# A change to a kernel

A Trainium2 kernel in raw Bass. Each change is traced through the code before it is run; then its result is given, and at the end why.

## The inputs

From the reference program:

~~~python
D_MODEL = 1024
BATCH = 1
SEQ = 256
DEPTH = 2
CHUNK = 64
Q_BLOCK = 128
N_A_LAYERS = DEPTH // 2
N_B_LAYERS = DEPTH - N_A_LAYERS
CONV_WIDTH = 31
D_FF = 4 * D_MODEL
N_HEADS = 8
QK_NOPE_DIM = 128
QK_ROPE_DIM = 64
QK_HEAD_DIM = QK_NOPE_DIM + QK_ROPE_DIM
V_HEAD_DIM = 128
Q_LORA_RANK = 384
KV_LORA_RANK = 256
ROPE_BASE = 10000.0
RMS_EPS = 1e-6
LN_EPS = 1e-5
HEAD_DIM = 64
ROPE_DIM = HEAD_DIM // 4
ROPE_THETA = 500000.0
N_FOX_HEADS = 8
N_DSA_HEADS = 8
N_MOBA_HEADS = D_MODEL // HEAD_DIM
DSA_KV_RANK = 128
DSA_NOPE_DIM = HEAD_DIM - ROPE_DIM
DSA_V_DIM = HEAD_DIM
N_IDX_HEADS = 4
IDX_DIM = 64
DSA_TOPK_MAX = 256
MOBA_BLOCK = 256
MOBA_TOPB_MAX = 3
D_FF_2 = 2816
CONV_WIDTH_2 = 3
MOBA_Q_CHUNK = 16
EPS = 1e-6
N_EVEN = (DEPTH + 1) // 2
N_ODD = DEPTH // 2
FOX_WIDTH = N_FOX_HEADS * HEAD_DIM
DSA_WIDTH = N_DSA_HEADS * HEAD_DIM
EVEN_IN_DIM = sum(EVEN_SIZES)
ODD_IN_DIM = 3 * N_MOBA_HEADS * HEAD_DIM
_drawn_inputs = setup_inputs
def setup_inputs(seed=0):
    out = dict(first_inputs(seed))
    for name, value in second_inputs(seed + 1).items():
        if name != "x":
            out[name + "_2"] = value
    return out
def setup_inputs(seed=0):
    import zlib
    import numpy as np
    out = dict(_drawn_inputs(seed))
    spreads = {}
    factors = {'conv_b_pw1': 2.865,
     'conv_ln_b': 2.749,
     'mla_q_norm_g': 3.315,
     'attn_norm_2': 8.0,
     'ffn_norm_2': 8.0,
     'final_norm_2': 2.91,
     'b_fox_f_2': 5.232,
     'g_ckv_2': 8.0,
     'w_uk_2': 2.951,
     'conv_b_2': 8.0}
    for name, (base, spread) in spreads.items():
        noise = np.random.default_rng([zlib.crc32(name.encode()), seed]).standard_normal(out[name].shape)
        drawn = base * np.exp(spread * noise) if base else spread * noise
        out[name] = __import__('jax').numpy.asarray(drawn.astype(out[name].dtype))
    for name, factor in factors.items():
        out[name] = (out[name] * factor).astype(out[name].dtype)
    return out
~~~

## The kernel

This version passes the check below. Parts that the changes do not touch are left out, as marked.

~~~python
from contextlib import ExitStack
import numpy as np
import concourse.bass as bass
from concourse import mybir
P = 128
D = 1024
T = 256
DC = D // P
TT = T // P
D_FF = 4096
FC = D_FF // P
D_FF2 = 2816
# ... lines 13 to 21 left out
NOPE, ROPE = 128, 64
Q_RANK, KV_RANK = 384, 256
MOBA_HEADS = 16
HD = 64
ROPE2 = 16
IDX_HEADS = 4
TOPK = T // 4
CHUNK = 64
UNIT = 4096
HALF = UNIT // 2
SW = 256.0
SX = 4.0
SF = 1.0
INV = 1.0 / (SW * SX)
INVF = 1.0 / (SW * SF)
RMS_EPS = 1e-6
# ... lines 38 to 49 left out
STREAM = [("pw1", 4), ("pw2", 2), ("ff1_0", 8), ("ff2_0", 8), ("kv", 1), ("dq", 1), ("ukv", 1), ("uq", 2),
          ("wo", 2), ("ff1_1", 8), ("ff2_1", 8), ("even", 6), ("oute", 2), ("up_0", 11), ("down_0", 8),
          ("odd", 6), ("outo", 2), ("up_1", 11), ("down_1", 8)]
FIRST = {}
UNITS = 0
for _name, _n in STREAM:
# ... lines 56 to 62 stand in the diff
WHOLE, DOWN = (0, HALF), (0, DOWN_HALF)
def span_of(g):
    for layer in range(2):
        first = 2 * FIRST[f"down_{layer}"]
        if first <= g < first + 2 * dict(STREAM)[f"down_{layer}"]:
            return DOWN_HALF * (g % 2), DOWN_HALF
    return HALF * (g % 2), USED.get(g, HALF)
# ... lines 70 to 73 left out
FOX_PAIRS = HEADS // 2
QUARTER = HALF // 4
SPREAD = (1, 2 * FIRST["uq"] + 5, 2)
def spread(step, last):
# ... lines 78 to 85 stand in the diff
           ("final", DC), ("g_ckv", 1), ("taps2_0", TAPS2 * GC), ("taps2_1", TAPS2 * GC), ("b_cv_0", GC),
           ("b_cv_1", GC), ("b_fox", HEADS), ("w_uk2", 4 * P), ("w_uv2", HEADS * HD)]
VCOL = {}
VCOLS = 0
for _name, _n in VECTORS:
    VCOL[_name] = VCOLS
    VCOLS += _n
CONSTANTS = [("ident", P), ("ones", P), ("shares", P), ("rms_eps", 1), ("input_eps", 1), ("ln_eps", 1), ("mla_mask", SPAN),
             ("causal", SPAN), ("swap", P), ("swap2", P), ("cos", T), ("sin", T), ("upto", TT * T), ("pick", FOX_PAIRS), ("freq2", 1), ("sign2", 1)]
CCOL = {}
CCOLS = 0
for _name, _n in CONSTANTS:
    CCOL[_name] = CCOLS
    CCOLS += _n
NORMS = [("mix_pre_0", DC), ("mix_post_0", DC), ("ffn_pre_0", DC), ("ffn_post_0", DC), ("mix_pre_1", DC),
         ("kv_norm", KV_RANK // P), ("q_norm", Q_RANK // P), ("mix_post_1", DC), ("ffn_pre_1", DC),
         ("ffn_post_1", DC), ("attn_0", DC), ("g_ckv", 1), ("ffn2_0", DC), ("attn_1", DC), ("ffn2_1", DC),
         ("final", DC)]
NORM_AT = {}
NORM_CHUNKS = dict(NORMS)
for _i, (_name, _n) in enumerate(NORMS):
    NORM_AT[_name] = _i
def _starts(names):
    at, found = 0, {}
    for name in names:
# ... lines 111 to 116 stand in the diff
POSTS = ("mix_post_0", "ffn_post_0", "mix_post_1", "ffn_post_1")
SCALE_AT = _starts(["kv_norm", "q_norm", "g_ckv"])
SQUARE_AT = _starts(["mix_pre_0", "ffn_pre_0", "mix_pre_1", "kv_norm", "q_norm", "ffn_pre_1", "attn_0", "g_ckv", "ffn2_0",
                     "attn_1", "ffn2_1"])
BY_TOKEN = (*POSTS, "final")
ADDED_AT = {_name: (DC - 1) * _i for _i, _name in enumerate(BY_TOKEN)}
# ... lines 123 to 125 left out
SPLIT_AT = _starts(["mix_pre_0", "layer_norm", "ffn_pre_0", "mix_pre_1", "kv_norm", "q_norm", "ffn_pre_1", "attn_0",
                    "ffn2_0", "attn_1", "ffn2_1"])
def constants():
    c = np.zeros((P, CCOLS), np.float32)
    def put(name, value):
        value = np.asarray(value, np.float32)
        c[:value.shape[0], CCOL[name]:CCOL[name] + value.shape[1]] = value
# ... lines 133 to 143 left out
    swap = np.zeros((P, P))
# ... lines 145 to 168 left out
def conformer_mla_fox_dsa_moba_kernel(nc, w_stream, vec_dram, band_dram, const_dram, x_dram, pos_dram, out_dram):
    with ExitStack() as ctx:
        def sb(name, shape, dt=F32):
            return ctx.enter_context(nc.sbuf_tensor(name, shape, dt))
        def sem(name):
            return ctx.enter_context(nc.semaphore(name))
        staged = sb("staged", [P, 2, UNIT])
        w_hi = sb("w_hi", [P, 2, UNIT], F16)
        w_lo = sb("w_lo", [P, 2, UNIT], F16)
        vec = sb("vec", [P, VCOLS])
# ... lines 179 to 181 left out
        sq = sb("sq", [P, DC, T])
        xn = sb("xn", [P, DC, T])
        x_hi = sb("x_hi", [P, DC, T], F16)
        x_lo = sb("x_lo", [P, DC, T], F16)
        f_hi = sb("f_hi", [P, FC, T], F16)
        f_lo = sb("f_lo", [P, FC, T], F16)
        qT = sb("qT", [P, 12, T])
        kT = sb("kT", [P, 9, T])
        val = f_lo[:, FC // 2:, :].rearrange("p c t -> p (c t)").bitcast(F32).rearrange("p (t d) -> p t d", t=TT)
        stat = sb("stat", [P, 5, T])
        tmp = sb("tmp", [P, 4, T])
# ... lines 193 to 210 left out
        LATE_SCALE = stat[:, 2, :]
# ... lines 212 to 224 left out
        ps = ctx.enter_context(nc.psum_tensor("ps", [P, 8, 512], F32))
        STAT = ps[:, 7, 0:T]
        TOKEN_SUMS = ps[:, 6:8, 0]
        TOKEN_SCALE = ps[:, 5, 0:T]
        def v(name, i=0, n=1):
            return vec[:, VCOL[name] + i:VCOL[name] + i + n]
        def k(name, n=None):
            n = n or dict(CONSTANTS)[name]
            return cst[:, CCOL[name]:CCOL[name] + n]
# ... lines 234 to 236 left out
        landed = [[sem(f"landed_{i}_{e}") for e in range(2)] for i in range(2)]
        hi_split = sem("hi_split")
        lo_split = sem("lo_split")
        squared = sem("squared")
# ... lines 241 to 260 left out
        summed = sem("summed")
        inverted = sem("inverted")
        rooted = sem("rooted")
        scaled = sem("scaled")
        gains_scaled = sem("gains_scaled")
# ... lines 266 to 269 left out
        x_hi_ready = sem("x_hi_ready")
        x_lo_ready = sem("x_lo_ready")
# ... lines 272 to 275 left out
        product = {n: sem(f"{n}_product") for n, _ in STREAM}
        drained = {n: sem(f"{n}_drained") for n, _ in STREAM if n not in h_ready}
# ... lines 278 to 318 left out
        dots_relu = sem("dots_relu")
        dots_added = sem("dots_added")
        A = {s: sem(f"heads_{s}") for s in ("scores", "peak", "exp", "inv", "norm", "turn", "probsT", "out", "o_hi", "o_lo")}
        BEFORE = {"mla": (0, 0, 0), "even": (HEADS, HEADS, DC), "moba": (HEADS + DC, HEADS + 2 * DC, 2 * DC)}
# ... lines 323 to 330 stand in the diff
                    (qT[:, 8 + hd // 2, P * t:P * t + P], rope_keys[:, hd % 2, 0:n])]
        def mla_out(hd):
            return ps[:, (7, 3)[hd % 2], 0:T]
        MLA_SCALE = float(NOPE + ROPE) ** -0.5
        MLA_STEPS = HEADS + OUT_LAG + 1
        def pair_tile(p):
            return qT[:, 2 * p:2 * p + 2, :] if p < 6 else kT[:, 2 * (p - 6):2 * (p - 6) + 2, :]
# ... lines 338 to 355 left out
            return n if n < 3 else (n - 3) % 2
        ROPES = [(kT, 8), (qT, 8), (qT, 9), (qT, 10), (qT, 11)]
        ROPE_AT = {"mla": 0, "even": 5, "odd": 11}
# ... lines 359 to 364 stand in the diff
        block = ctx.enter_context(nc.Block())
        @block.sync
        def _(sp):
            for e in range(2):
                half = slice(DC // 2 * e, DC // 2 * e + DC // 2)
                sp.dma_start(h[:, half, :], x_dram[:, half, :]).then_inc((x_loaded, x_loaded_2)[e], 16)
                if not e:
                    small = VCOL["w_uk2"]
                    sp.dma_start(vec[:, 0:small], vec_dram[:, 0:small]).then_inc(gains_loaded, 16)
            for e in range(2):
                output = slice(D * e, D * e + D)
                sp.dma_start(staged[:, 0, output], w_stream[0, :, output]).then_inc((landed_early, landed[0][0])[e], 16)
            early = CCOL["mla_mask"]
            sp.dma_start(cst[:, 0:early], const_dram[:, 0:early]).then_inc(loaded, 16)
            sp.dma_start(staged[:, 0, HALF:], w_stream[0, :, HALF:]).then_inc(landed[0][1], 16)
            def load(u, s, e):
                at = slice(HALF * e, HALF * e + HALF)
                sp.dma_start(staged[:, s:s + 1, at], w_stream[bass.ds(u, 1), :, at].rearrange("u p n -> p u n")).then_inc(
# ... lines 383 to 413 left out
            def stream(first, end, columns):
                def unit(i, u, whole=False):
                    for e in range(2):
                        if not whole:
                            sp.wait_ge(lo_split, i * 4 + (2 * u - 3 + e))
                        elif e == 0:
                            sp.wait_ge(lo_split, 2 * u - 2)
                        at = slice(columns // 2 * e, columns // 2 * e + columns // 2)
                        sp.dma_start(staged[:, u % 2:u % 2 + 1, at],
                                     w_stream[bass.ds(i * 2 + u, 1), :, at].rearrange("u p n -> p u n")).then_inc(
                            landed[u % 2][e], 16)
# ... lines 425 to 445 left out
        def _(pe):
            def weights(s, o, n):
                return w_hi[:, s, o:o + n], w_lo[:, s, o:o + n]
            def features(out, s, o, kc, xh, xl, fresh=None):
                for c in range(kc):
                    if fresh:
                        fresh(c)
                    wh, wl = weights(s, o + P * c, P)
                    pe.matmul(out, wh, xh[:, c, :], start=(c == 0), stop=False)
                    pe.matmul(out, wh, xl[:, c, :], start=False, stop=False)
                    last = pe.matmul(out, wl, xh[:, c, :], start=False, stop=(c == kc - 1))
                return last
            def part(name, s, first, end, kc, xh, xl, c):
                for j in range(first, end):
                    out = ps[:, j, 0:T]
                    wh, wl = weights(s, (j * kc + c) * P, P)
# ... lines 462 to 466 left out
            def together(name, n, xh, xl, norm, squares=True):
                arrived(2 * FIRST[name] + (n - 1) // 2)
                for c in range(DC):
                    if squares and c:
                        add_square(norm, c - 1)
                    pe.wait_ge(x_hi_ready, SPLIT_AT[norm] + c + 1)
                    for j in range(n):
                        wh, wl = weights(FIRST[name] % 2, (j * DC + c) * P, P)
                        pe.matmul(ps[:, j, 0:T], wh, xh[:, c, :], start=(c == 0), stop=False)
                        pe.matmul(ps[:, j, 0:T], wl, xh[:, c, :], start=False, stop=False)
                    pe.wait_ge(x_lo_ready, SPLIT_AT[norm] + c + 1)
                    for j in range(n):
                        wh, wl = weights(FIRST[name] % 2, (j * DC + c) * P, P)
                        last = pe.matmul(ps[:, j, 0:T], wh, xl[:, c, :], start=False, stop=(c == DC - 1))
                        if c == DC - 1:
                            last.then_inc(product[name], 1)
            def rows(out, s, o, n, kc, xh, xl, t, fresh=None):
                for c in range(kc):
                    if fresh:
                        fresh(c)
                    wh, wl = weights(s, o + n * c, n)
# ... lines 488 to 492 left out
            def bank(name, n):
# ... lines 494 to 496 left out
            def arrived(g):
                pe.wait_ge(lo_split, g + 1)
# ... lines 499 to 536 left out
            def add_square(name, c):
                if c == 0:
                    pe.wait_ge(rooted, NORM_AT[name])
                pe.wait_ge(squared, SQUARE_AT[name] + c + 1)
                last = pe.matmul(STAT, k("ones"), sq[:, c, :], start=(c == 0), stop=(c == DC - 1))
                if c == DC - 1:
                    last.then_inc(summed, 1)
# ... lines 544 to 555 left out
            def columns(name):
                pe.wait_ge(inverted, NORM_AT[name] + 1)
                for t in range(TT):
                    last = pe.transpose(ps[:, 7, P * t:P * t + P], LATE_SCALE[:, P * t:P * t + P], k("ident"))
                last.then_inc(col_turned, 1)
            def linear(name, per_unit, xh, xl, fresh=None, done=0):
                u0 = FIRST[name]
                n = 0
                for u in range(u0, u0 + dict(STREAM)[name]):
                    for j in range(per_unit):
                        if n >= done:
                            if j in (0, (per_unit + 1) // 2) or n == done:
                                arrived(2 * u + (j >= (per_unit + 1) // 2))
                            features(ps[:, bank(name, n), 0:T], u % 2, j * DC * P, DC, xh, xl,
                                     fresh if n == 0 else None).then_inc(product[name], 1)
                        n += 1
            def swap(i):
                b, c = ROPES[i]
                if i >= 2:
                    pe.wait_ge(turned, i - 1)
                pe.matmul(ps[:, 4 + i % 2, 0:T], k("swap"), b[:, c, :], start=True, stop=True).then_inc(swapped, 1)
# ... lines 577 to 698 left out
            def second_gate(first, end):
                if first == 0:
                    pe.wait_ge(lo_split, 1)
                for c in range(first, end):
                    wh, wl = weights(u0 % 2, (DC + c) * P, P)
# ... lines 704 to 792 left out
            def mlp(layer):
                one, two = f"ff1_{layer}", f"ff2_{layer}"
                u0 = FIRST[one]
                def hidden_chunk(i, n):
                    s, j = n // 4, n % 4
                    if j % 2 == 0:
                        pe.wait_ge(lo_split, i * 4 + (2 * (u0 + s) + j // 2 + 1))
                    wait_from(pe, drained[one], i * 8 + (n + 1 - RING))
                    features(ps[:, n % RING, 0:T], (u0 + s) % 2, j * DC * P, DC, x_hi, x_lo).then_inc(product[one], 1)
# ... lines 802 to 809 left out
                pe.sem_inc(drained[two], 2)
                u0 = FIRST[two]
                with pe.Fori(0, dict(STREAM)[two] // 2) as i:
                    for s in range(2):
                        pe.wait_ge(lo_split, i * 4 + (2 * (u0 + s) + 2))
                        pe.wait_ge(drained[two], i * 2 + (s + 1))
                        features(ps[:, s, 0:T], (u0 + s) % 2, 0, FC, f_hi, f_lo,
                                 None if s else hidden(f_lo_ready[layer], FC)).then_inc(product[two], 1)
                sums(f"ffn_post_{layer}")
# ... lines 819 to 849 stand in the diff
                    b = bank("ukv", n)
                    for c in range(2):
                        o = HALF + D * c + 512 * half
                        wh, wl = weights(u % 2, o, 512)
                        xh, xl = (y[:, 8 + c, P * t:P * t + P] for y in (f_hi, f_lo))
                        pe.matmul(ps[:, b, :], xh, wh, start=(c == 0), stop=False)
                        pe.matmul(ps[:, b, :], xh, wl, start=False, stop=False)
                        last = pe.matmul(ps[:, b, :], xl, wh, start=False, stop=(c == 1))
                    last.then_inc(product["ukv"], 1)
                    n += 1
            u = FIRST["uq"]
            pe.wait_ge(x_lo_ready, SPLIT_AT["q_norm"] + Q_RANK // P)
            for j in range(12):
                if j in (0, 5, 10):
                    arrived(2 * u + (0, 1, 2)[(0, 5, 10).index(j)])
                if j < RING:
                    pe.wait_ge(drained["ukv"], 12 - RING + j + 1)
                b = bank("uq", j)
# ... lines 868 to 873 stand in the diff
                if j == 9:
                    pe.wait_ge(turned, 5)
                    pe.wait_ge(drained["uq"], 6)
                    attention(0, 2)
            attention(2, 3)
            pe.wait_ge(drained["uq"], 12)
            attention(3, behind="wo")
            linear("wo", 4, x_hi, x_lo, done=2)
# ... lines 882 to 888 left out
            def chunk(n, j, at, first=0, end=DC):
# ... lines 890 to 893 left out
                for c in range(first, end):
                    wh, wl = weights(u % 2, at + P * c, P)
# ... lines 896 to 900 left out
            def fox_values(t, first, end):
# ... lines 902 to 904 left out
                for c in range(first, end):
                    if c % (DC // 2) == 0:
                        arrived(2 * u + c // (DC // 2))
                    wh, wl = weights(u % 2, 512 * c, 512)
# ... lines 909 to 1035 left out
            def glu_mlp(layer):
                up, down = f"up_{layer}", f"down_{layer}"
                u0, units = FIRST[up], dict(STREAM)[up]
                def both_first():
                    arrived(2 * u0)
                    for c in range(DC):
                        pe.wait_ge(x_lo_ready, SPLIT_AT[f"ffn2_{layer}"] + c + 1)
                        for e in range(2):
                            wh, wl = weights(u0 % 2, (e * DC + c) * P, P)
# ... lines 1045 to 1051 left out
                def unit(i, s):
                    for j in range(2):
                        if isinstance(i, int) and i == s == j == 0:
                            both_first()
                            continue
                        pe.wait_ge(lo_split, i * 4 + (2 * (u0 + s) + j + 1))
                        n = 2 * s + j
                        sl = (u0 + s) % 2
                        wait_from(pe, drained[up], i * 4 + (n - 1))
                        features(ps[:, j, 0:T], sl, 2 * j * DC * P, DC, *g_in).then_inc(product[up], 1)
                        wait_from(pe, u_drained[layer], i * 4 + (n - 3))
                        features(ps[:, 2 + n, 0:T], sl, (2 * j + 1) * DC * P, DC, *g_in).then_inc(u_product[layer], 1)
# ... lines 1064 to 1089 left out
            def values(half, t, fresh=None):
                n, u = odd_values_at(half, t), u0 + ODD_VALUES[half]
                arrived(2 * u + 1)
                if n >= 3:
                    pe.wait_ge(drained["odd"], n - 1)
                rows(ps[:, odd_bank(n), :], u % 2, 0, 512, DC, x_hi, x_lo, t, fresh).then_inc(product["odd"], 1)
            def pair_product(p, which, first, end):
# ... lines 1097 to 1102 left out
                for c in range(first, end):
                    wh, wl = weights(u % 2, ((2 * (p % 2) + which) * DC + c) * P, P)
# ... lines 1105 to 1157 left out
            pe.wait_ge(rooted, NORM_AT["final"])
# ... lines 1159 to 1164 left out
            pe.wait_ge(last_squared, BY_TOKEN.index("final") + 1)
            for t in range(TT):
                last = pe.matmul(ps[:, 6 + t, 0:1], sq[:, DC - 1, P * t:P * t + P], k("ones", 1), start=False, stop=True)
            last.then_inc(summed, 1)
# ... lines 1169 to 1174 left out
        def _(act):
            def hi(g, s, at, n=HALF, o=None):
                o = HALF * (g % 2) if o is None else o
                act.wait_ge(landed[s][g % 2], at)
                act.activation(w_hi[:, s, o:o + n], staged[:, s, o:o + n], ACT.Copy, scale=SW).then_inc(hi_split, 1)
            def split(g):
# ... lines 1181 to 1186 stand in the diff
                ins = act.activation(w_hi[:, g // 2 % 2, o:o + QUARTER], staged[:, g // 2 % 2, o:o + QUARTER], ACT.Copy,
                                     scale=SW)
                if q == 3:
                    ins.then_inc(hi_split, 1)
            def squares(name, src, ready):
                for c in range(NORM_CHUNKS[name]):
                    ready(c)
                    act.activation(sq[:, c, :], src[:, c, :], ACT.Square).then_inc(squared, 1)
            def root(name):
                late = name in LATE
                act.wait_ge(summed, NORM_AT[name] + 1)
# ... lines 1198 to 1203 stand in the diff
                act.activation(by_token[:, 0:1], by_token[:, 11:12], ACT.Sqrt)
                act.wait_ge(ready, n)
                act.activation(sq[:, DC - 1, :], src, ACT.Square, bias=bias, scale=scale).then_inc(last_squared, 1)
            def begin(name, dst, ready, i, c, ahead=0, posted=None):
                if posted is None:
                    act.wait_ge(ready, i * 2 + (c + 1 + ahead))
                elif c:
                    act.wait_ge(ready, c)
# ... lines 1212 to 1222 stand in the diff
                act.activation(late_col[:], ps[:, 7, 0:T].rearrange("p (t q) -> p t q", t=TT)[:, :, 0], ACT.Copy).then_inc(
                    col_ready, 1)
            def his(name, dst):
                base = SCALE_AT[name]
                for c in range(NORM_CHUNKS[name]):
                    act.wait_ge(scaled, base + c + 1)
                    act.activation(dst[:, c, :], xn[:, c, :], ACT.Copy, scale=SX).then_inc(x_hi_ready, 1)
            def evac(name, n, dst, scale=INV, cols=T):
                act.wait_ge(product[name], n + 1)
                act.activation(dst, ps[:, n % RING, 0:cols], ACT.Copy, scale=scale).then_inc(drained[name], 1)
# ... lines 1233 to 1242 left out
            def joined(name, norm):
                def high(c):
                    act.wait_ge(h_ready[name], c + 1)
                    act.activation(g_in[0][:, c, :], h[:, c, :], ACT.Copy, scale=v(norm, c)).then_inc(x_hi_ready, 1)
# ... lines 1247 to 1331 left out
            def shift(j):
                for r in range(2):
# ... lines 1334 to 1336 left out
                    act.activation(shifted[:, j % 2, 0, 2 * r:2 * r + 2, :], ps[:, 4 + 2 * r:6 + 2 * r, 0:SHIFTED], ACT.Copy,
                                   scale=SX).then_inc(shift_hi, 1)
            def band(j):
                act.wait_ge(band_loaded[j % 4], 16 * (j // 4 + 1))
                n = TAP_SET * TAP_STEPS
                act.activation(banded[0][:, n * j:n * j + n, :].rearrange("p n b -> p (n b)"), staged_band(j), ACT.Copy,
                               scale=SW).then_inc(band_hi, 1)
# ... lines 1344 to 1383 left out
            def mlp(layer):
                one, two = f"ff1_{layer}", f"ff2_{layer}"
# ... lines 1386 to 1389 left out
                def hidden_chunk(i, n):
# ... lines 1391 to 1398 left out
                    act.activation(f_hi[:, bass.ds(i * 8 + n, 1), :], r, ACT.Square, scale=SF ** 0.5).then_inc(
# ... lines 1400 to 1405 left out
                if layer == 0:
                    act.wait_ge(tables, 1)
                    act.activation(tmp[:, 2, :], tmp[:, 0, :], ACT.Sin).then_inc(sines, 1)
                    act.activation(tmp[:, 3, :], tmp[:, 0, :], ACT.Sin, scale=0.5).then_inc(sines, 1)
                u0, units = FIRST[two], dict(STREAM)[two]
                def unit(i, s):
                    act.wait_ge(product[two], i * 2 + (s + 1))
                    for e in range(2):
                        g = 2 * (u0 + s) + e + 4
                        hi(g, g // 2 % 2, i * 16 + 16 * (g // 4 + 1))
# ... lines 1416 to 1422 stand in the diff
                u = FIRST[name] + dict(STREAM)[name] - 1
                act.wait_ge(product[name], dict(STREAM)[name])
# ... lines 1425 to 1452 stand in the diff
                if n == 2:
                    root("q_norm")
                if n == 5:
                    his("q_norm", f_hi[:, 10:13])
            split(2 * FIRST["dq"] + 5)
# ... lines 1458 to 1582 left out
            def glu_mlp(layer, last_stage):
# ... lines 1584 to 1588 left out
                u0, units = FIRST[up], dict(STREAM)[up]
# ... lines 1590 to 1619 left out
                def unit(i, s, splits=True, halves=DOWN):
                    act.wait_ge(product[down], i * 2 + (s + 1))
                    o, size = halves
                    for e in range(2 * splits):
                        g = 2 * (u0 + s) + e + 4
                        hi(g, g // 2 % 2, i * 16 + 16 * (g // 4 + 1), size, o + size * e)
                    if not last_stage:
                        begin("attn_1", x_hi, h_ready[down], i, s, 2)
# ... lines 1628 to 1641 left out
            def values(half, t):
                odd_evict(odd_values_at(half, t), val[:, t, 512 * half:512 * half + 512], late_col[:, t:t + 1], 512)
# ... lines 1644 to 1790 left out
        def _(dve):
            steps = [0]
            def step(ins):
                steps[0] += 1
                ins.then_inc(dve_step, 1)
                return steps[0]
            def chain(ins):
                dve.wait_ge(dve_step, step(ins))
            def lo(s, e, at, n=HALF, o=None):
                o = HALF * e if o is None else o
                dve.wait_ge(hi_split, at)
                dve.scalar_tensor_tensor(w_lo[:, s, o:o + n], staged[:, s, o:o + n], SW, w_hi[:, s, o:o + n],
                                         ALU.mult, ALU.subtract).then_inc(lo_split, 1)
            def split(g):
# ... lines 1805 to 1834 stand in the diff
            def post(name, norm, dst):
                dve.wait_ge(scale_rows, BY_TOKEN.index(name) + 1)
                for c in range(DC + 2):
                    if c < DC:
                        dve.scalar_tensor_tensor(m[:, c, :], m[:, c, :], v(name, c), TOKEN_SCALE, ALU.mult,
                                                 ALU.mult).then_inc(m_scaled, 1)
                    if c == 0:
                        dve.wait_ge(m_scaled, DC * POSTS.index(name) + 1)
                        dve.tensor_tensor(h[:, 0, :], h[:, 0, :], m[:, 0, :], ALU.add).then_inc(h_first, 1)
                    if c >= 2:
                        low(norm, c - 2, dst)
            def evac(name, n, dst, scale=INV):
                dve.wait_ge(product[name], n + 1)
                dve.tensor_scalar(dst, ps[:, n % RING, 0:T], scale, None, ALU.mult).then_inc(drained[name], 1)
            def add_square(src, c, at, loop=None):
                i, per = loop or (0, 0)
                dve.tensor_tensor(sq[:, c:c + 1, :], src, src, ALU.mult).then_inc(m_squared, 1)
                dve.wait_ge(m_squared, i * per + (at + 1))
                if at:
                    dve.wait_ge(m_added, i * per + at)
                dve.tensor_tensor(stat[:, 3:4, :], stat[:, 3:4, :], sq[:, c:c + 1, :], ALU.add).then_inc(m_added, 1)
# ... lines 1856 to 1872 left out
            def joined_into_h(name, norm, banks):
                def add(n):
# ... lines 1875 to 1916 left out
            def quarter(g, q):
# ... lines 1918 to 1920 left out
                ins = dve.scalar_tensor_tensor(w_lo[at], staged[at], SW, w_hi[at], ALU.mult, ALU.subtract)
# ... lines 1922 to 1974 left out
            def angles():
# ... lines 1976 to 1979 left out
                whole = 1.5 * 2.0 ** 23
# ... lines 1981 to 1988 left out
                dve.tensor_scalar(tmp[:, 0, :], sq[:, 1, :], 3.1415925, -3.1415925, ALU.min, ALU.max).then_inc(tables, 1)
# ... lines 1990 to 2004 left out
            at = slice(VCOL[SCALED_GAINS[0]], VCOL[SCALED_GAINS[-1]] + DC)
            dve.tensor_scalar(vec[:, at], vec[:, at], SX, None, ALU.mult).then_inc(gains_scaled, 1)
            dve.wait_ge(gains_scaled, 1)
            for c in range(DC):
                low("mix_pre_0", c, (x_hi, x_lo))
            for q in range(2):
                o = D * q
                dve.wait_ge((early_hi, hi_split)[q], 1)
# ... lines 2013 to 2018 stand in the diff
            def shift(j):
                for r in range(2):
                    dve.wait_ge(shift_hi, 2 * j + r + 1)
                    dve.scalar_tensor_tensor(shifted[:, j % 2, 1, 2 * r:2 * r + 2, :], ps[:, 4 + 2 * r:6 + 2 * r, 0:SHIFTED], SX,
                                             shifted[:, j % 2, 0, 2 * r:2 * r + 2, :], ALU.mult, ALU.subtract).then_inc(
                        shift_lo, 1)
            for j in range(DC):
                gate, value = m[:, 2 * (j % 2), :], m[:, 2 * (j % 2) + 1, :]
                dve.wait_ge(product["pw1"], 2 * j + 1)
                dve.tensor_tensor(gate, ps[:, 2 * j % 3, 0:T], LATE_SCALE, ALU.mult).then_inc(drained["pw1"], 1)
# ... lines 2029 to 2033 left out
                dve.tensor_tensor(value, ps[:, (2 * j + 1) % 3, 0:T], LATE_SCALE, ALU.mult).then_inc(drained["pw1"], 1)
# ... lines 2035 to 2080 left out
            def mlp(layer):
                one, two = f"ff1_{layer}", f"ff2_{layer}"
# ... lines 2083 to 2086 left out
                def hidden_low(i, n):
# ... lines 2088 to 2090 left out
                    dve.scalar_tensor_tensor(f_lo[:, at, :], f, SF, f_hi[:, at, :], ALU.mult, ALU.subtract).then_inc(
# ... lines 2092 to 2104 left out
                with dve.Fori(1, dict(STREAM)[one] // 2) as i:
                    for n in range(8):
                        hidden_chunk(i, n)
                hidden_low(0, FC - 1)
                split(2 * FIRST[two] + 3)
                if layer == 0:
# ... lines 2111 to 2123 stand in the diff
                        g = 2 * (u0 + s) + e + 4
                        lo(g // 2 % 2, e, i * 4 + (g + 1))
                last = dict(STREAM)[two] // 2 - 1
# ... lines 2127 to 2158 stand in the diff
                split(2 * FIRST["ukv"] + 4 + e)
            for i in range(1, 5):
                rope(i)
            u0 = FIRST["uq"]
# ... lines 2163 to 2170 left out
            dve.wait_ge(inverted, NORM_AT["attn_0"] + 1)
# ... lines 2172 to 2291 left out
            def glu_mlp(layer):
# ... lines 2293 to 2336 left out
                u0, units = FIRST[down], dict(STREAM)[down]
                if layer:
                    chain(dve.memset(stat[:, 3, :], 0.0))
                def unit(i, s, splits=True, halves=DOWN):
# ... lines 2341 to 2356 left out
                        dve.scalar_tensor_tensor(x_lo[:, at, :], hc, vec[:, bass.ds(i * 2 + (VCOL["attn_1"] + s), 1)],
                                                 x_hi[:, at, :], ALU.mult, ALU.subtract).then_inc(x_lo_ready, 1)
# ... lines 2359 to 2414 left out
def columns(w):
    r, n = w.shape
    return list(np.ascontiguousarray(w.reshape(r // P, P, n // P, P).transpose(2, 1, 0, 3)).reshape(n // P, P, r))
def whole(w):
    r, n = w.shape
    return np.ascontiguousarray(w.reshape(r // P, P, n).transpose(1, 0, 2)).reshape(P, r // P * n)
def stream_of(a):
    out = np.zeros((UNITS, P, UNIT), np.float32)
    def put(name, unit, at, blocks):
        for b in blocks:
            out[FIRST[name] + unit, :, at:at + b.shape[1]] = b
            at += b.shape[1]
    def fill(name, chunks, per_unit, first=0):
        for u in range(0, len(chunks), per_unit):
            put(name, first + u // per_unit, 0, chunks[u:u + per_unit])
    def woven(w):
        c = columns(w)
        n = len(c) // 2
        return c[:n], c[n:]
    first, gate = woven(a["conv_w_pw1"][0])
    fill("pw1", [x for g, y in zip(gate, first) for x in (g, y)], 4)
    fill("pw2", columns(a["conv_w_pw2"][0]), 4)
    for layer in range(2):
# ... lines 2438 to 2445 stand in the diff
    uq = columns(np.concatenate([uq[:, :, NOPE:].reshape(Q_RANK, -1), uq[:, :, :NOPE].reshape(Q_RANK, -1)], axis=1))
    put("uq", 0, 0, uq[0:5])
    put("uq", 0, HALF, uq[5:10])
    put("uq", 1, 0, uq[10:12])
    fill("wo", columns(a["mla_w_o"][0]), 4)
# ... lines 2451 to 2454 left out
    dq, ckv, dkr, iq, ik, iw = np.split(w, np.cumsum([wide, P, ROPE2, IDX_HEADS * HD, HD]), axis=1)
# ... lines 2456 to 2465 left out
    for layer in range(2):
# ... lines 2467 to 2488 left out
    def put(name, value):
        x = np.asarray(value, np.float32).reshape(-1, P).T
        out[:, VCOL[name]:VCOL[name] + x.shape[1]] = x
    for layer in range(2):
# ... lines 2493 to 2527 left out
~~~

## The check

Each version is built for the chip and then run in the instruction-level simulator with its race detector on. The run must end, and the outputs must be finite and agree with the reference within bounds. A version can fail by a data race, a semaphore race, a deadlock, NaN or inf, wrong values, a read of memory that it has not written, or a refusal by the build. The simulator fills memory that was never written with NaN and refuses most reads of bytes that still belong to an earlier tile. The race detector takes semaphore waits and drains, with what follows from them, as order. Queue order serves between TensorE's matmuls and transposes, except in the row-tile case below; on another engine it does not order a compute instruction's write after an earlier compute instruction's read, whatever the distance. It also counts as data races, when nothing orders them, two engines on one PSUM bank and 32-partition quadrant, reads included; two matmuls from different row tiles of one tiling mode into one bank and quadrant; and two Pool instructions in which different Q7 cores both read or both write the same 16 partitions, the cores being counted from each operand's start partition. A wait on an engine's compute instruction covers its earlier compute instructions. Most reads of SBUF or PSUM bytes last written under another tensor's name are refused, padding included.

## Change 1, to the kernel above

~~~diff
--- before.py
+++ after.py
@@ -56,7 +56,7 @@
     FIRST[_name] = UNITS
     UNITS += _n
 HALVES = 2 * UNITS
-USED = {2 * FIRST["kv"] + 1: 3 * D - HALF, 2 * FIRST["dq"] + 1: 3 * D - HALF, 2 * FIRST["uq"]: 5 * Q_RANK,
+USED = {2 * FIRST["uq"]: 5 * Q_RANK,
         2 * FIRST["uq"] + 1: 5 * Q_RANK, 2 * FIRST["uq"] + 2: 2 * Q_RANK, 2 * FIRST["uq"] + 3: 1,
         2 * FIRST["even"] + 2: D, 2 * FIRST["even"] + 3: 1}
 DOWN_HALF = D_FF2 // 2
@@ -78,8 +78,10 @@
     first, g, halves = SPREAD
     n = step - first
     return [(g + q // 4, q % 4) for q in range(max(n, 0), 4 * halves if last else min(n + 1, 4 * halves))]
-SCALED_GAINS = ("mix_pre_0", "ffn_pre_0", "mix_pre_1", "kv_in", "ffn_pre_1", "attn_0", "ffn2_0", "attn_1", "ffn2_1")
-VECTORS = [*((_name, DC) for _name in SCALED_GAINS), ("mix_post_0", DC),
+SCALED_GAINS = ("mix_pre_0", "ffn_pre_0", "ffn_pre_1", "attn_0", "ffn2_0", "attn_1", "ffn2_1")
+WEIGHT_GAINS = {"kv": "kv_in", "dq": "mix_pre_1"}
+GAINED = 3 * P
+VECTORS = [*((_name, DC) for _name in SCALED_GAINS), *((_name, DC) for _name in WEIGHT_GAINS.values()), ("mix_post_0", DC),
            ("mix_post_1", DC),
            ("ffn_post_0", DC), ("ffn_post_1", DC), ("b_pw1", 2 * DC),
            ("b_dw", DC), ("ln_g", DC), ("ln_b", DC), ("b_pw2", DC), ("q_norm", Q_RANK // P), ("kv_norm", KV_RANK // P),
@@ -111,6 +113,8 @@
         found[name] = at
         at += NORM_CHUNKS.get(name, DC)
     return found
+LATENT = ("kv_norm", "q_norm")
+INVERTED = {**NORM_AT, "kv_norm": NORM_AT["mix_pre_1"], "q_norm": NORM_AT["kv_norm"], "mix_pre_1": NORM_AT["q_norm"]}
 LATE = ("mix_pre_0", "ffn_pre_0", "mix_pre_1", "ffn_pre_1", "attn_0", "ffn2_0", "attn_1", "ffn2_1")
 LATE_ADDED = ("ffn2_0", "attn_1", "ffn2_1")
 ADDED_CHUNKS = {"ffn2_0": DC // 2, "attn_1": DC, "ffn2_1": DC // 2}
@@ -323,8 +327,8 @@
         def before(kind):
             groups, heads, chunks = BEFORE[kind]
             return {s: chunks if s in ("o_hi", "o_lo") else heads if s == "peak" else groups for s in A}
-        q_in_hi = sem("q_in_hi")
-        q_in_lo = sem("q_in_lo")
+        eps_terms = sem("eps_terms")
+        key_scaled = sem("key_scaled")
         def mla_terms(hd, t):
             n = P * (t + 1)
             return [(qT[:, hd, P * t:P * t + P], kT[:, hd, 0:n]),
@@ -359,6 +363,9 @@
         ODD_ROWS = 15
         def added_before(name):
             return sum(ADDED_CHUNKS[n] - 1 for n in LATE_ADDED[:LATE_ADDED.index(name)])
+        def gained_columns(c):
+            o = HALF * (c // (DC // 2)) + GAINED * (c % (DC // 2))
+            return slice(o, o + GAINED)
         def wait_from(engine, semaphore, value):
             if not isinstance(value, int) or value > 0:
                 engine.wait_ge(semaphore, value)
@@ -819,31 +826,51 @@
                 keep_warm(4)
             mlp(0)
             pe.wait_ge(late_loaded, 48)
-            together("kv", 2, f_hi, f_lo, "mix_pre_1")
+            def with_gain(name, first, c):
+                u = FIRST[name]
+                if c % (DC // 2) == 0:
+                    arrived(2 * u + c // (DC // 2))
+                o = gained_columns(c).start
+                for j in range(3):
+                    wh, wl = weights(u % 2, o + P * j, P)
+                    pe.matmul(ps[:, first + j, 0:T], wh, f_hi[:, c, :], start=(c == 0), stop=False)
+                    pe.matmul(ps[:, first + j, 0:T], wl, f_hi[:, c, :], start=False, stop=False)
+                if name == "kv":
+                    pe.wait_ge(x_lo_ready, SPLIT_AT["mix_pre_1"] + c + 1)
+                for j in range(3):
+                    wh, wl = weights(u % 2, o + P * j, P)
+                    last = pe.matmul(ps[:, first + j, 0:T], wh, f_lo[:, c, :], start=False, stop=(c == DC - 1))
+                    if c == DC - 1:
+                        last.then_inc(product[name], 1)
+            def latent_sums(name):
+                pe.wait_ge(rooted, NORM_AT[name])
+                pe.wait_ge(eps_terms, len(LATENT))
+                pe.matmul(STAT, k("ones"), tmp[:, LATENT.index(name), :], start=True, stop=False)
+                for c in range(NORM_CHUNKS[name]):
+                    pe.wait_ge(squared, SQUARE_AT[name] + c + 1)
+                    last = pe.matmul(STAT, k("ones"), sq[:, c, :], start=False, stop=(c == NORM_CHUNKS[name] - 1))
+                last.then_inc(summed, 1)
+            for c in range(DC):
+                if c:
+                    add_square("mix_pre_1", c - 1)
+                pe.wait_ge(x_hi_ready, SPLIT_AT["mix_pre_1"] + c + 1)
+                with_gain("kv", 0, c)
             add_square("mix_pre_1", DC - 1)
-            linear("kv", 3, f_hi, f_lo, done=2)
-            u = FIRST["dq"]
-            for j in range(3):
-                if j != 1:
-                    arrived(2 * u + j // 2)
-                features(ps[:, 4 + j, 0:T], u % 2, j * D, DC, x_hi, x_lo,
-                         None if j else lambda c: pe.wait_ge(q_in_lo, c + 1)).then_inc(product["dq"], 1)
-                if j == 0:
-                    sums("kv_norm")
+            for c in range(DC):
+                with_gain("dq", 4, c)
+                if c == 2:
+                    latent_sums("kv_norm")
             u = FIRST["ukv"]
             arrived(2 * u)
             pe.wait_ge(x_lo_ready, SPLIT_AT["kv_norm"] + KV_RANK // P)
-            pe.wait_ge(drained["kv"], 3)
+            pe.wait_ge(drained["kv"], 1)
             n = 0
             for j in range(HEADS):
                 b = bank("ukv", n)
                 features(ps[:, b, 0:T], u % 2, 2 * P * j, 2, f_hi[:, 8:10], f_lo[:, 8:10]).then_inc(product["ukv"], 1)
                 n += 1
                 if j == 2:
-                    sums("q_norm")
-                if j == 3:
-                    pe.wait_ge(drained["dq"], 3)
-                    swap(0)
+                    latent_sums("q_norm")
             arrived(2 * u + 1)
             for half in range(2):
                 for t in range(TT):
@@ -868,6 +895,9 @@
                 s, o = ((u % 2, 384 * j) if j < 5 else (u % 2, HALF + 384 * (j - 5)) if j < 10 else
                         ((u + 1) % 2, 384 * (j - 10)))
                 features(ps[:, b, 0:T], s, o, 3, f_hi[:, 10:13], f_lo[:, 10:13]).then_inc(product["uq"], 1)
+                if j == 1:
+                    pe.wait_ge(key_scaled, 1)
+                    swap(0)
                 if 2 <= j < 6:
                     pe.wait_ge(drained["uq"], j - 1)
                     swap(j - 1)
@@ -1181,6 +1211,15 @@
                 if g < HALVES:
                     o, n = span_of(g)
                     hi(g, g // 2 % 2, 16 * (g // 4 + 1), n, o)
+            def with_gain(name, chunks):
+                s = FIRST[name] % 2
+                for c in chunks:
+                    g = 2 * FIRST[name] + c // (DC // 2)
+                    at = gained_columns(c)
+                    act.wait_ge(landed[s][g % 2], 16 * (g // 4 + 1))
+                    ins = act.activation(w_hi[:, s, at], staged[:, s, at], ACT.Copy, scale=v(WEIGHT_GAINS[name], c))
+                    if c % (DC // 2) == DC // 2 - 1:
+                        ins.then_inc(hi_split, 1)
             def quarter(g, q):
                 o = HALF * (g % 2) + QUARTER * q
                 act.wait_ge(landed[g // 2 % 2][g % 2], 16 * (g // 4 + 1))
@@ -1198,6 +1237,9 @@
                 if name in BY_TOKEN:
                     act.activation(by_token[:, 0:2], TOKEN_SUMS, ACT.Sqrt, bias=k("rms_eps"), scale=1.0 / D).then_inc(rooted, 1)
                     return
+                if name in LATENT:
+                    act.activation(stat[:, 3, :], STAT, ACT.Sqrt, scale=INV ** -2 / (P * NORM_CHUNKS[name])).then_inc(rooted, 1)
+                    return
                 act.activation(stat[:, 0, :], STAT, ACT.Sqrt, bias=k("input_eps" if late else "rms_eps"),
                                scale=(INV ** -2 if late else 1.0) / (P * NORM_CHUNKS[name])).then_inc(rooted, 1)
             def last_square(ready, n, src, scale=1.0, bias=0.0):
@@ -1212,11 +1254,8 @@
                 else:
                     act.wait_ge(h_first, POSTS.index(posted) + 1)
                 at = bass.ds(i * 2 + c, 1)
-                act.activation(dst[:, at, :], h[:, at, :], ACT.Copy,
-                               scale=vec[:, bass.ds(i * 2 + (VCOL["kv_in" if name == "mix_pre_1" else name] + c), 1)]
-                               ).then_inc(x_hi_ready, 1)
-                if name == "mix_pre_1":
-                    act.activation(x_hi[:, at, :], h[:, at, :], ACT.Copy, scale=v(name, c)).then_inc(q_in_hi, 1)
+                gain = SX if name == "mix_pre_1" else vec[:, bass.ds(i * 2 + (VCOL[name] + c), 1)]
+                act.activation(dst[:, at, :], h[:, at, :], ACT.Copy, scale=gain).then_inc(x_hi_ready, 1)
                 act.activation(sq[:, at, :], h[:, at, :], ACT.Square).then_inc(squared, 1)
             def columns(n):
                 act.wait_ge(col_turned, n)
@@ -1416,7 +1455,12 @@
                 with act.Fori(0, units // 2 - 1) as i:
                     unit(i, 0)
                     unit(i, 1)
-                unit(units // 2 - 1, 0)
+                if layer == 0:
+                    act.wait_ge(gains_scaled, 2)
+                    act.wait_ge(product[two], units - 1)
+                    with_gain("kv", range(DC))
+                else:
+                    unit(units // 2 - 1, 0)
                 last_square(product[two], DC, ps[:, 1, 0:T], INVF)
                 root(f"ffn_post_{layer}")
             def last_halves(name, e):
@@ -1425,28 +1469,25 @@
                 split(2 * u + e + 4)
             act.wait_ge(gains_scaled, 1)
             mlp(0)
-            last_halves("ff2_0", 0)
+            act.wait_ge(product["ff2_0"], dict(STREAM)["ff2_0"])
+            with_gain("dq", range(3))
             for c in range(DC):
                 begin("mix_pre_1", f_hi, h_ready["ffn_0"], 0, c, posted="ffn_post_0")
-            last_halves("ff2_0", 1)
+            with_gain("dq", range(3, DC))
             root("mix_pre_1")
-            u0 = FIRST["kv"]
-            act.wait_ge(product["kv"], 2)
-            split(2 * u0 + 4)
-            squares("kv_norm", kT, lambda c: act.wait_ge(drained["kv"], c + 1))
+            def latent_squares(name, banks, made):
+                for c in range(NORM_CHUNKS[name]):
+                    act.wait_ge(product[made], c + 1)
+                    act.activation(sq[:, c, :], ps[:, banks[c], 0:T], ACT.Square, scale=INV).then_inc(squared, 1)
+            latent_squares("kv_norm", (0, 1), "kv")
             act.wait_ge(product["kv"], 3)
-            split(2 * u0 + 5)
-            u0 = FIRST["dq"]
-            def square_latent(n):
-                act.wait_ge(drained["dq"], n + 1)
-                act.activation(sq[:, n, :], qT[:, n, :], ACT.Square).then_inc(squared, 1)
+            act.activation(kT[:, 8, :], ps[:, 2, 0:T], ACT.Copy).then_inc(drained["kv"], 1)
             root("kv_norm")
-            square_latent(0)
-            square_latent(1)
+            split(2 * FIRST["kv"] + 4)
             his("kv_norm", f_hi[:, 8:10])
-            square_latent(2)
-            act.wait_ge(product["dq"], 3)
-            split(2 * u0 + 4)
+            split(2 * FIRST["kv"] + 5)
+            latent_squares("q_norm", (4, 5, 6), "dq")
+            split(2 * FIRST["dq"] + 4)
             u0 = FIRST["ukv"]
             for n in range(8):
                 evac("ukv", n, kT[:, n, :])
@@ -1805,30 +1846,39 @@
                 if g < HALVES:
                     o, n = span_of(g)
                     lo(g // 2 % 2, g % 2, g + 1, n, o)
+            def with_gain(name, chunks):
+                s = FIRST[name] % 2
+                for c in chunks:
+                    g = 2 * FIRST[name] + c // (DC // 2)
+                    at = gained_columns(c)
+                    dve.wait_ge(hi_split, g + 1)
+                    ins = dve.scalar_tensor_tensor(w_lo[:, s, at], staged[:, s, at], v(WEIGHT_GAINS[name], c), w_hi[:, s, at],
+                                                   ALU.mult, ALU.subtract)
+                    if c % (DC // 2) == DC // 2 - 1:
+                        ins.then_inc(lo_split, 1)
             def invert(name):
                 dve.wait_ge(rooted, NORM_AT[name] + 1)
+                if name in LATENT:
+                    dve.reciprocal(stat[:, 1, :], stat[:, 3, :]).then_inc(inverted, 1)
+                    return
                 if name in BY_TOKEN:
                     dve.reciprocal(by_token[:, 2:4], by_token[:, 0:2]).then_inc(inverted, 1)
                     return
                 dve.reciprocal(LATE_SCALE if name in LATE else stat[:, 1, :], stat[:, 0, :]).then_inc(inverted, 1)
             def low(name, c, dst):
                 dve.wait_ge(x_hi_ready, SPLIT_AT[name] + c + 1)
-                dve.scalar_tensor_tensor(dst[1][:, c, :], h[:, c, :], v("kv_in" if name == "mix_pre_1" else name, c),
+                dve.scalar_tensor_tensor(dst[1][:, c, :], h[:, c, :], SX if name == "mix_pre_1" else v(name, c),
                                          dst[0][:, c, :], ALU.mult, ALU.subtract).then_inc(x_lo_ready, 1)
-                if name == "mix_pre_1":
-                    dve.wait_ge(q_in_hi, c + 1)
-                    dve.scalar_tensor_tensor(x_lo[:, c, :], h[:, c, :], v(name, c), x_hi[:, c, :], ALU.mult,
-                                             ALU.subtract).then_inc(q_in_lo, 1)
             def x_lows(name, c, dst):
                 dve.wait_ge(x_hi_ready, SPLIT_AT[name] + c + 1)
                 dve.scalar_tensor_tensor(dst[1][:, c, :], xn[:, c, :], SX, dst[0][:, c, :], ALU.mult,
                                          ALU.subtract).then_inc(x_lo_ready, 1)
-            def scale(name, src, gain, dst):
+            def scale(name, first, dst):
                 n = NORM_CHUNKS[name]
-                dve.wait_ge(inverted, NORM_AT[name] + 1)
+                dve.wait_ge(inverted, INVERTED[name] + 1)
                 for c in range(n + 1):
                     if c < n:
-                        dve.scalar_tensor_tensor(xn[:, c, :], src[:, c, :], v(gain, c), stat[:, 1, :], ALU.mult,
+                        dve.scalar_tensor_tensor(xn[:, c, :], ps[:, first + c, 0:T], v(name, c), stat[:, 1, :], ALU.mult,
                                                  ALU.mult).then_inc(scaled, 1)
                     if c:
                         x_lows(name, c - 1, dst)
@@ -2013,6 +2063,9 @@
                 dve.scalar_tensor_tensor(w_lo[:, 0, o:o + D], staged[:, 0, o:o + D], SW, w_hi[:, 0, o:o + D],
                                          ALU.mult, ALU.subtract).then_inc((early_lo, lo_split)[q], 1)
             split(1)
+            at = slice(VCOL["kv_in"], VCOL["mix_pre_1"] + DC)
+            dve.tensor_scalar(vec[:, at], vec[:, at], SW, None, ALU.mult).then_inc(gains_scaled, 1)
+            dve.wait_ge(gains_scaled, 2)
             invert("mix_pre_0")
             dve.wait_ge(inverted, NORM_AT["mix_pre_0"] + 1)
             u0 = FIRST["pw1"]
@@ -2111,13 +2164,13 @@
                     angles()
                 u0 = FIRST[two]
                 chain(dve.memset(stat[:, 3, :], 0.0))
-                def unit(i, s, splits=True):
+                def unit(i, s, splits=True, squares=False):
                     dve.wait_ge(product[two], i * 2 + (s + 1))
-                    if not splits:
+                    if not splits and not squares:
                         dve.wait_ge(last_squared, BY_TOKEN.index(f"ffn_post_{layer}") + 1)
                     mc = m[:, bass.ds(i * 2 + s, 1), :]
                     dve.tensor_scalar(mc, ps[:, s:s + 1, 0:T], INVF, None, ALU.mult).then_inc(drained[two], 1)
-                    if splits:
+                    if splits or squares:
                         dve.wait_ge(drained[two], i * 2 + (s + 3))
                         add_square(mc, s, ADDED_AT[f"ffn_post_{layer}"] + s, (i, 2))
                     for e in range(2 * splits):
@@ -2127,32 +2180,31 @@
                 with dve.Fori(0, last) as i:
                     unit(i, 0)
                     unit(i, 1)
-                unit(last, 0)
+                unit(last, 0, layer == 1, True)
+                if layer == 0:
+                    with_gain("kv", range(DC))
                 unit(last, 1, False)
                 invert(f"ffn_post_{layer}")
                 post(f"ffn_post_{layer}", *(("mix_pre_1", (f_hi, f_lo)), ("attn_0", (x_hi, x_lo)))[layer])
-                split(2 * (u0 + 2 * last + 1) + 4)
+                if layer:
+                    split(2 * (u0 + 2 * last + 1) + 4)
             mlp(0)
+            with_gain("dq", range(DC))
+            dve.wait_ge(rooted, NORM_AT["mix_pre_1"] + 1)
+            for e, name in enumerate(LATENT):
+                n = NORM_CHUNKS[name]
+                dve.tensor_scalar(tmp[:, e, :], STAT, n * RMS_EPS / D, n * RMS_EPS ** 2, ALU.mult, ALU.add).then_inc(eps_terms, 1)
+            invert("kv_norm")
+            scale("kv_norm", 0, (f_hi[:, 8:10], f_lo[:, 8:10]))
+            split(2 * FIRST["kv"] + 4)
+            split(2 * FIRST["kv"] + 5)
+            invert("q_norm")
+            scale("q_norm", 4, (f_hi[:, 10:13], f_lo[:, 10:13]))
+            split(2 * FIRST["dq"] + 4)
             invert("mix_pre_1")
-            dve.wait_ge(inverted, NORM_AT["mix_pre_1"] + 1)
-            u0 = FIRST["kv"]
-            def latent(name, n, dst, bank):
-                dve.wait_ge(product[name], n + 1)
-                dve.tensor_tensor(dst, ps[:, bank, 0:T], LATE_SCALE, ALU.mult).then_inc(drained[name], 1)
-            latent("kv", 0, kT[:, 0, :], 0)
-            split(2 * u0 + 3)
-            latent("kv", 1, kT[:, 1, :], 1)
-            split(2 * u0 + 4)
-            latent("kv", 2, kT[:, 8, :], 2)
-            latent("dq", 0, qT[:, 0, :], 4)
-            invert("kv_norm")
-            latent("dq", 1, qT[:, 1, :], 5)
-            scale("kv_norm", kT, "kv_norm", (f_hi[:, 8:10], f_lo[:, 8:10]))
-            latent("dq", 2, qT[:, 2, :], 6)
-            split(2 * u0 + 5)
-            split(2 * FIRST["dq"] + 4)
-            invert("q_norm")
-            scale("q_norm", qT, "q_norm", (f_hi[:, 10:13], f_lo[:, 10:13]))
+            dve.wait_ge(inverted, INVERTED["mix_pre_1"] + 1)
+            dve.wait_ge(drained["kv"], 1)
+            dve.tensor_tensor(kT[:, 8, :], kT[:, 8, :], LATE_SCALE, ALU.mult).then_inc(key_scaled, 1)
             rope(0)
             split(2 * FIRST["dq"] + 5)
             for e in range(2):
@@ -2438,8 +2490,10 @@
         fill(f"ff1_{layer}", columns(a["w_ff1"][layer]), 4)
         fill(f"ff2_{layer}", columns(a["w_ff2"][layer]), 1)
     kr = a["kv_w_kr"]
-    put("kv", 0, 0, columns(np.concatenate([a["kv_w_dkv"], kr, kr], axis=1)))
-    put("dq", 0, 0, columns(a["mla_w_dq"][0]))
+    for name, w in (("kv", np.concatenate([a["kv_w_dkv"], kr, kr], axis=1)), ("dq", a["mla_w_dq"][0])):
+        w = whole(w)
+        for e in range(2):
+            put(name, 0, HALF * e, [w[:, GAINED * DC // 2 * e:GAINED * DC // 2 * (e + 1)]])
     put("ukv", 0, 0, columns(a["kv_w_uk"]))
     put("ukv", 0, HALF, [whole(a["kv_w_uv"])])
     uq = a["mla_w_uq"][0].reshape(Q_RANK, HEADS, NOPE + ROPE)
~~~

### Trace

1. Hunks, in order.
- `USED` loses the two second halves of kv and dq, so they take the `HALF` default.
- `SCALED_GAINS` loses `mix_pre_1` and `kv_in`. `WEIGHT_GAINS` and `GAINED = 384` appear, and `VECTORS` is reordered.
- `LATENT` and `INVERTED` are new.
- `eps_terms` and `key_scaled` replace `q_in_hi` and `q_in_lo`. `gained_columns` is new.
- PE: `with_gain` (banks 0-2 for kv, 4-6 for dq) and `latent_sums` (bank 7) are added, and `swap(0)` moves into the uq loop.
- ACT: weight splits carry gains. `root` of a latent writes `stat[:, 3, :]`. `begin` scales by `SX`. Latents are squared from PSUM, and `kT[:, 8, :]` is copied raw.
- DVE: low splits carry gains, `eps_terms` are written to `tmp[:, 0:2]`, `scale` reads PSUM, and `mix_pre_1` is inverted last.
- Host: kv and dq are packed by `whole`.

2. Is the algebra sound? Raw y gives y·r/sqrt(r²·mean(y²)+eps) = y/sqrt(mean(y²)+eps·(S/D+eps)). Each partition of tmp holds n·eps·S/D + n·eps². The ones matmul multiplies this by P, and `root` divides by P·n. The squares carry `scale=INV` and the root carries `INV ** -2`, so the reciprocal contains one INV, which cancels the SW·SX in PSUM. The values agree.

3. Layout: `whole(w)` is [128, 8·384=3072], and each half takes 1536 ≤ 2048. `gained_columns(5)` = 2048+384, which matches `put(name, 0, HALF * e, ...)`. `weights(u % 2, o + P * j, P)` picks column block j of chunk c.

4. Gains: `VCOL["kv_in"]` and `VCOL["mix_pre_1"]` are adjacent in `VECTORS`, 16 columns outside the SX-scaled slice, and they are multiplied by SW once. ACT holds `act.wait_ge(gains_scaled, 2)` before the kv split, and DVE waits on the same value itself. Pointer scalars on ACT and DVE are legal fp32 [P,1] operands.

5. Split counts: FIRST kv=22, dq=23, ukv=24, uq=25. The ff2 loop splits units 16-21, through g=43, so both counts stand at 44. `with_gain("kv")` adds at c=3 and c=7: 45, 46. The dq pass makes 47, 48. `split(48)` to `split(51)` follow in order on both engines. The removed `split(2 * (u0 + 2 * last + 1) + 4)` covered g=46, and `split(2 * u0 + 3)` covered g=47; both are replaced.

6. Could ACT overwrite weights still being read? The kv split uses slot 0 and waits for product 7, so unit 20 is finished. The dq split uses slot 1 and waits for product 8. `split(48)` follows `act.wait_ge(product["kv"], 3)`. `split(50)` follows latent squares that wait for product dq 3. Low writes follow through `hi_split`.

7. Removed waits around ff2: `unit(last, 0, False, True)` skips the `last_squared` wait. It reads bank 0 while ACT's `last_square` reads bank 1, so there is no shared bank. `unit(last, 1, False)` still waits.

8. PSUM at kv and dq: bank 1 was read by `last_square`, and TOKEN_SCALE in bank 5 is read by `post`. kv's first matmul waits for `x_hi_ready`, which comes after `h_first`, itself after DVE's drains. dq starts after kv waited for the eighth `x_lo_ready`, which post-dates the last `m_scaled`. Both are ordered.

9. Bank 7: `root("mix_pre_1")` reads STAT, DVE waits for rooted 5 before its two reads, and PE waits for `eps_terms` 2 before rewriting. For q, PE waits for rooted 6. No two engines meet there.

10. Banks 0-2 and 4-6: DVE's `scale` waits for `INVERTED[name] + 1`, 5 for kv and 6 for q. That follows rooted, summed and squared, so the ACT reads precede it. ukv overwrites banks 0-2 after `x_lo_ready` for both kv chunks and `drained["kv"]` 1, which ACT issues after its squares. `swap(0)` writes bank 4 after the uq wait on q's lows.

11. Semaphore order of inversion: four earlier inversions, then kv=5, q=6, mix_pre_1=7. `INVERTED["mix_pre_1"] + 1` = 7. Root order is unchanged (5, 6, 7), so `rooted` thresholds hold.

12. Reuse of `stat[:, 1, :]` and `xn`: does the q inversion race with DVE's own kv reads? It waits for rooted 7. ACT reached that root after `his("kv_norm")` waited for both `scaled`; PE reached `latent_sums("q_norm")` after the kv `x_lo_ready`. Both reads are covered. `stat[:, 3, :]`: the q root follows that same `his`, which follows the kv reciprocal through `inverted`. The earlier sum in `stat[:, 3, :]` was consumed before ffn_post's root.

13. `sq`: kv squares rewrite chunks 0-1 after product kv, which follows PE's `add_square` reads of them. q squares wait for product dq, and PE read the kv squares at c==2, before that.

14. Deadlock at the moved swap: PE runs uq j=0 and j=1 needing lo_split 51, which DVE's `split(2 * FIRST["dq"] + 4)` gives before `rope(0)`. The g=51 split is needed only at j=5. `key_scaled` needs inverted 7 and `drained["kv"]`, both free of uq. uq's `drained["ukv"]` 9 and 10 concern value drains in lines left out. The printed DVE stretch up to `rope(0)` contains none of them.

15. Loop between ACT and DVE: `scale("kv_norm")` needs `his`, behind ACT's `split(48)`. That DMA needs lo_split 45, already given. `his("q_norm")` at n==5 needs q scaled; its root comes at n==2. PE's sums at j==2 need q squares, which ACT issued before the evacuations. No cycle appears.

16. `tmp[:, 0:2]`: ACT's sine reads of `tmp[:, 0, :]` precede its root, which DVE awaits. Other readers of tmp stand in left-out lines. The key path: `kT[:, 8, :]` is written by ACT, scaled after `drained["kv"]`, and read by PE after `key_scaled`.

17. Weighing: no fault was found. The riskiest access is DVE's read of latents in PSUM before ukv overwrites banks 0-2, closed by `pe.wait_ge(x_lo_ready, SPLIT_AT["kv_norm"] + KV_RANK // P)`. What remains open is unseen use of tmp and of `stat[:, 3, :]`. The forecast is a pass.

Verdict before the run: it passes the check (chance of passing: 82 in 100).

### Result

The version passed the check.

## Why change 1 passed

A near version failed with a data race:

~~~text
PsumBankConflict: PSUM bank conflict (core 0): Activation READ(ps) and the earlier DVE READ(ps) both use PSUM bank 7, partitions 0-31, and nothing orders them: the earlier instruction is DVE instruction #318 and engine Activation is only synchronized with DVE instructions through #308.
[cut]
~~~

From that version to this one:

~~~diff
--- before.py
+++ after.py
@@ -2191,5 +2191,5 @@
             mlp(0)
             with_gain("dq", range(DC))
-            dve.wait_ge(summed, NORM_AT["mix_pre_1"] + 1)
+            dve.wait_ge(rooted, NORM_AT["mix_pre_1"] + 1)
             for e, name in enumerate(LATENT):
                 n = NORM_CHUNKS[name]
~~~

The tightest spot is PSUM bank 7. `STAT` is read there by ACT, in `root("mix_pre_1")`, and now also by DVE, in the two new instructions `dve.tensor_scalar(tmp[:, e, :], STAT, ...)`. `dve.wait_ge(rooted, NORM_AT["mix_pre_1"] + 1)` puts both DVE reads after ACT's read, because the `rooted` increment rides on that `Sqrt` activation.

The near version waited on `summed` instead. That semaphore shows only that TensorE has finished the sum, and `root` waits on the same `summed` value, so ACT and DVE were released together onto one bank. The message names exactly that kind of pair: an Activation READ and an earlier DVE READ of `ps` in bank 7, partitions 0-31, with nothing ordering them. It gives a DVE instruction number but no source line; the pair is likely the `eps_terms` reads and the `mix_pre_1` root.

Reads against reads count: the check says so, and the Trainium skill's PSUM page lists them among collisions on one bank and quadrant.

After the DVE reads, `pe.wait_ge(eps_terms, len(LATENT))` holds TensorE from rewriting bank 7. The next ACT read of `STAT` then follows through `summed`.

On a chip. No chip run of this version is shown, and a pass in the simulator leaves that open.

The trace in hindsight. The forecast was right. Step 9 decided it: "DVE waits for rooted 5 before its two reads" is the line in which the near version differs. Recounted, `NORM_AT["mix_pre_1"]` is 4, so the wait is for 5, and the kv and q roots give 6 and 7. Step 17 named another access as riskiest, the latent reads before ukv; that one is closed by the line it quotes. Steps 14 and 16 rested partly on left-out lines: the `drained["ukv"]` increments and other uses of `tmp`. The pass settles both for the checker. Step 5's counts hold: 44 before kv, 46 after it, 48 after dq. Step 7 is wrong to speak of removed waits: before the change, `unit(last, 0)` ran with `splits=True` and skipped the `last_squared` wait as well; its finding on banks 0 and 1 holds.

To carry over. When a change adds a second engine's read of a PSUM bank, check that its wait comes from the other reader's completion, not only from the TensorE write that both readers wait for.
